# A change to a kernel

A Trainium2 kernel in Tile for eight cores. Each change is traced through the code before it is run; then its result is given, and at the end why.

## The inputs

From the reference program:

~~~python
D_MODEL = 1024
BATCH = 1
SEQ = 512
DEPTH = 1
FOX_HEADS = 8
FOX_HEAD_DIM = 64
FOX_WIDTH = FOX_HEADS * FOX_HEAD_DIM
Q_BLOCK = 128
SSD_HEADS = 8
SSD_HEAD_DIM = 64
SSD_WIDTH = SSD_HEADS * SSD_HEAD_DIM
SSD_GROUPS = 2
SSD_STATE = 64
SSD_CONV = 4
SSD_CHUNK = 128
SSD_CONV_DIM = SSD_WIDTH + 2 * SSD_GROUPS * SSD_STATE
S5_GROUP = 16
S5_WIDTH = 512
S5_GROUPS = S5_WIDTH // S5_GROUP
S5_STATE = 64
D_FF = 2816
FFN_CONV = 3
N_BRANCH = 3
BRANCH_WIDTH = 512
ALPHA = (2 * DEPTH) ** 0.25
BETA = (8 * DEPTH) ** -0.25
LN_EPS = 1e-5
RMS_EPS = 1e-5
D_IN_PROJ = 3 * FOX_WIDTH + FOX_HEADS + SSD_WIDTH + SSD_CONV_DIM + SSD_HEADS + S5_WIDTH + N_BRANCH * D_MODEL
kernel_name = "fox_ssd_s5_gated_hybrid_deepnorm"
_first_inputs = setup_float32
_narrow_inputs = setup_float32
~~~

The reference program's inputs, by name, type and shape, before any split over the cores:

~~~text
x: bfloat16 [1, 512, 1024]
w_in: bfloat16 [1, 1024, 6416]
fox_f_bias: bfloat16 [1, 8]
ssd_conv_w: bfloat16 [1, 4, 768]
ssd_conv_b: bfloat16 [1, 768]
ssd_dt_bias: bfloat16 [1, 8]
ssd_a_log: bfloat16 [1, 8]
ssd_d: bfloat16 [1, 8]
ssd_norm_w: bfloat16 [1, 512]
s5_a_re: bfloat16 [1, 32, 64]
s5_a_im: bfloat16 [1, 32, 64]
s5_b_re: bfloat16 [1, 32, 64, 16]
s5_b_im: bfloat16 [1, 32, 64, 16]
s5_c_re: bfloat16 [1, 32, 16, 64]
s5_c_im: bfloat16 [1, 32, 16, 64]
s5_log_step: bfloat16 [1, 32]
s5_d: bfloat16 [1, 512]
s5_w_glu: bfloat16 [1, 512, 512]
s5_b_glu: bfloat16 [1, 512]
w_branch: bfloat16 [1, 3, 512, 1024]
b_gate: bfloat16 [1, 3, 1024]
w_out: bfloat16 [1, 1024, 1024]
ln1_g: bfloat16 [1, 1024]
ln1_b: bfloat16 [1, 1024]
ffn_w_up: bfloat16 [1, 1024, 5632]
ffn_conv_w: bfloat16 [1, 3, 5632]
ffn_conv_b: bfloat16 [1, 5632]
ffn_w_down: bfloat16 [1, 2816, 1024]
ln2_g: bfloat16 [1, 1024]
ln2_b: bfloat16 [1, 1024]
~~~

## The kernel

This version passes the check below. Parts that the changes do not touch are left out, as marked.

~~~python
import math
import ml_dtypes
import numpy as np
import concourse.bass as bass
from concourse import mybir
F32 = mybir.dt.float32
BF = mybir.dt.bfloat16
A = mybir.AluOpType
AF = mybir.ActivationFunctionType
AX = mybir.AxisListType
ALL8 = ("core_a", "core_b", "hbm")
GROUPS = [list(range(8))]
O_Q, O_K, O_V, O_F, O_Z, O_X, O_DT, O_U, O_G = 0, 512, 1024, 1536, 1544, 2056, 2824, 2832, 3344
DFF = 2816
ALPHA = 2.0 ** 0.25
MAGIC = 12582912.0
def input_shard_spec():
    return {
        "fox_f_bias": (None, ALL8),
        "ssd_dt_bias": (None, ALL8),
        "ssd_a_log": (None, ALL8),
        "ssd_d": (None, ALL8),
# ... lines 23 to 34 left out
def _const_table():
# ... lines 36 to 38 left out
    mask_q = np.where(p[None, :] > p[:, None], 1e30, 0.0)
    pair = np.where((p[:, None] % 64) == (p[None, :] % 64), 0.5, 0.0)
    dvec = np.tile(np.arange(9), (128, 1))
    cvec = np.tile(np.arange(64), (128, 1))
    sgn = np.where(p < 64, 1.0, -1.0)[:, None]
    gmask = np.stack([(p // 16 == g) for g in range(4)], 1)
# ... lines 45 to 50 left out
def kernel(tc, ins, outs):
    nc = tc.nc
    V, S, G, T, Y = nc.vector, nc.scalar, nc.gpsimd, nc.tensor, nc.sync
    out = outs[0][0]
    x, w_in = ins["x"][0], ins["w_in"][0]
    pid = nc.partition_id()
# ... lines 57 to 59 left out
    import contextlib
    st = contextlib.ExitStack()
    with st:
        sb = st.enter_context(tc.sbuf_pool(name="sb", bufs=1))
        pp = st.enter_context(tc.psum_pool(name="pp", bufs=8))
        W32 = {"cum", "cfb", "ab", "th", "th2", "zt", "sz", "yg", "yr", "ax", "ax1",
               "yr2", "angt", "ang", "bt1", "bt2", "ct1", "ct2", "r1", "r2", "gs", "h1", "h2", "sinc", "sp", "am",
               "e0", "e1", "e2", "e3", "lg0", "lg1", "lg2", "lg3", "sg0", "sg1", "sg2",
               "fs00", "fs01", "fs10", "fs11", "fs20", "fs21"}
        W16 = {"mt0", "mt1", "mt2", "mt3", "pb0", "pb1", "pb2", "pb3", "pts0", "pts1", "pts2", "pts3", "xh1", "xh2", "sq",
               "mg0", "mg1", "mg2", "x1t", "ob", "vT", "eya", "eyb", "xbb", "tgl0", "tgl1", "tgl2", "tgl3"}
        TAGS = {"xs": "big_a", "ro": "big_a", "ncm": "big_b", "rx": "big_b"}
        def tl(shape, dt, name):
            if name in W32:
                return sb.tile(shape, dt, name=name, tag="w32", bufs=14)
            if name in W16:
                return sb.tile(shape, dt, name=name, tag="w16", bufs=8)
            if name in TAGS:
                return sb.tile(shape, dt, name=name, tag=TAGS[name])
            return sb.tile(shape, dt, name=name)
        def ps(dt=F32, n=512):
            return pp.tile([128, n], dt, name="ps", tag="ps", bufs=6)
        def acc():
            return pp.tile([128, 512], F32, name="acc", tag="acc", bufs=2)
        xs = tl([128, 4, 1024], BF, "xs")
        xr = x.rearrange("(b p) d -> p b d", p=128)
        ct = tl([128, table.shape[1]], BF, "ct")
        s5p = tl([128, 12], BF, "s5p")
        b1 = tl([128, 4, 16], BF, "b1")
        b2 = tl([128, 4, 16], BF, "b2")
        cn1 = tl([64, 2, 64], BF, "cn1")
        cn2 = tl([64, 2, 64], BF, "cn2")
        w3 = w_in.rearrange("(k p) c -> p k c", p=128)
        w_fd2 = tl([128, 8, 2], BF, "w_fd2")
        wall = sb.tile([128, 8, 8, 128], BF, name="wall", tag="big16a")
        w_uc, w_xb, w_qk, w_vz, w_fd = [wall[:, i] for i in range(5)]
        w_g = [wall[:, 5 + r] for r in range(3)]
        grp = pid // 4
        colb = tl([128, 21], BF, "colb")
        brow = tl([1, 192], BF, "brow")
        m8 = tl([128, 8], F32, "m8")
        cw = ins["ssd_conv_w"][0].rearrange("k c -> c k")
        cb = ins["ssd_conv_b"]
        one = lambda n: ins[n][0].rearrange("(c o) -> c o", o=1)
        def wcol(q, dst, off, n=64):
            q.dma_start(out=dst, in_=w3[:, :, bass.ds(off, n)])
        V.memset(colb[:], 0.0)
        with nc.allow_non_contiguous_dma(reason="small parameters"):
            S.dma_start(out=ct[:], in_=ctab[:, :])
            G.dma_start(out=s5p[:, 8:12], in_=ins["s5_log_step"][0].partition_broadcast(128))
            Y.dma_start(out=xs[:, 0, :], in_=xr[:, 0, :])
            Y.dma_start(out=xs[:, 1, :], in_=xr[:, 1, :])
            for h in range(2):
                sl = slice(64 * h, 64 * h + 64)
                S.dma_start(out=s5p[sl, 0:4], in_=ins["s5_a_re"][0].rearrange("g n -> n g"))
                S.dma_start(out=s5p[sl, 4:8], in_=ins["s5_a_im"][0].rearrange("g n -> n g"))
            Y.dma_start(out=xs[:, 2, :], in_=xr[:, 2, :])
            Y.dma_start(out=xs[:, 3, :], in_=xr[:, 3, :])
            S.dma_start(out=w_fd2[:, :, 0:1], in_=w3[:, :, bass.ds(O_F + pid, 1)])
            S.dma_start(out=w_fd2[:, :, 1:2], in_=w3[:, :, bass.ds(O_DT + pid, 1)])
            G.dma_start(out=colb[0:64, 0:1], in_=ins["fox_f_bias"][0].partition_broadcast(64))
            G.dma_start(out=colb[64:128, 0:1], in_=ins["ssd_dt_bias"][0].partition_broadcast(64))
            G.dma_start(out=colb[:, 1:2], in_=ins["ssd_a_log"][0].partition_broadcast(128))
            G.dma_start(out=colb[0:64, 9:13], in_=cw[bass.ds(pid * 64, 64), :])
            G.dma_start(out=colb[64:128, 9:13], in_=cw[bass.ds(512 + grp * 64, 64), :])
            G.dma_start(out=colb[64:128, 13:17], in_=cw[bass.ds(640 + grp * 64, 64), :])
            wcol(Y, w_xb[:, :, 0:64], O_X + pid * 64)
            wcol(Y, w_xb[:, :, 64:128], O_X + 512 + grp * 64)
            for h in range(2):
                sl = slice(64 * h, 64 * h + 64)
                o = slice(64 - 64 * h, 128 - 64 * h)
                Y.dma_start(out=b1[sl], in_=ins["s5_b_re" if h == 0 else "s5_b_im"][0].rearrange("g n h -> n g h"))
                Y.dma_start(out=b2[o], in_=ins["s5_b_re" if h == 0 else "s5_b_im"][0].rearrange("g n h -> n g h"))
            for i, nm in enumerate(("s5_c_re", "s5_c_im")):
                Y.dma_start(out=cn1[:, i, :], in_=ins[nm][0].rearrange("g h n -> (g h) n"))
                Y.dma_start(out=cn2[:, 1 - i, :], in_=ins[nm][0].rearrange("g h n -> (g h) n"))
            wcol(Y, w_uc[:, :, 0:64], O_U + pid * 64)
            wcol(Y, w_uc[:, :, 64:128], O_X + 640 + grp * 64)
            wcol(Y, w_qk[:, :, 0:64], O_Q + pid * 64)
            wcol(Y, w_qk[:, :, 64:128], O_K + pid * 64)
            wcol(Y, w_vz[:, :, 0:64], O_V + pid * 64)
            wcol(Y, w_vz[:, :, 64:128], O_Z + pid * 64)
            G.dma_start(out=brow[:, 0:64], in_=cb[:, bass.ds(pid * 64, 64)])
            G.dma_start(out=brow[:, 64:128], in_=cb[:, bass.ds(512 + grp * 64, 64)])
            G.dma_start(out=brow[:, 128:192], in_=cb[:, bass.ds(640 + grp * 64, 64)])
            G.dma_start(out=colb[0:64, 5:6], in_=one("s5_d"))
            G.dma_start(out=colb[64:128, 2:3], in_=ins["ssd_d"][0].partition_broadcast(64))
            for r in range(3):
# ... lines 148 to 153 left out
        Y.dma_start(out=wg[:], in_=ins["s5_w_glu"][0].rearrange("(q a) c -> q a c", a=4))
        wab = tl([128, 3, 4, 128], BF, "wab")
        Y.dma_start(out=wab[:], in_=ins["w_branch"][0].rearrange("b (q a) c -> q b a c", a=4))
        wo = tl([128, 8, 1024], BF, "wo")
        Y.dma_start(out=wo[:], in_=ins["w_out"][0].rearrange("(k p) c -> p k c", p=128))
# ... lines 159 to 162 left out
        for i, nm in enumerate(("ln1_g", "ln1_b", "ln2_g", "ln2_b")):
# ... lines 164 to 166 left out
        MS = (128, 128, 96)
# ... lines 168 to 175 left out
        def load_down(m, wt):
            wdt[m] = sb.tile([128, 8, 1024], BF, name=f"wd{m}", tag=("wd0", "big16a", "big16b")[m])
            with tc.issue_after(wt.ins):
                G.dma_start(out=wdt[m][0:MS[m]], in_=wdv[128 * m:128 * m + MS[m]])
        def cst(i):
            return ct[:, offs[i][0]:offs[i][1]]
        idb, mask_t, mask_q, pairb, dvec, cvec, sgnb, nsgnb, gmaskb = [cst(i) for i in range(9)]
        onesr = tl([128, 512], F32, "onesr")
        V.memset(onesr[:], 1.0)
        oneb = tl([128, 512], BF, "oneb")
        V.memset(oneb[:], 1.0)
        nhalf = tl([128, 4], F32, "nhalf")
        V.memset(nhalf[:], -0.5)
        nega = tl([128, 1], F32, "nega")
        V.memset(nega[:], -1.0)
        eps = tl([128, 1], F32, "eps")
        V.memset(eps[:], 1e-5)
        ca = tl([128, 4 * 592], BF, "ca")
        V.memset(ca[:], 0.0)
        bbp = tl([128, 4 * 80], BF, "bbp")
# ... lines 196 to 200 left out
        V.tensor_copy(sg6[:], ct[:, offs[6][0]:offs[8][1]])
        sgn, nsgn, gmask = sg6[:, 0:1], sg6[:, 1:2], sg6[:, 2:6]
        lam = tl([128, 4], F32, "lam")
        V.tensor_scalar(lam[:], s5p[:, 0:4], -1e-4, None, op0=A.min)
        aim = tl([128, 4], F32, "aim")
        V.tensor_copy(aim[:], s5p[:, 4:8])
        step = tl([128, 4], F32, "step")
        S.activation(step[:], s5p[:, 8:12], AF.Exp)
# ... lines 209 to 213 left out
        V.tensor_tensor(tmp_m[:], lr[:].unsqueeze(2).to_broadcast([128, 4, 9]), dv_b, op=A.mult)
        S.activation(mag[:], tmp_m[:], AF.Exp)
        def frac(dst, src, tmp):
            V.tensor_scalar(tmp, src, MAGIC, MAGIC, op0=A.add, op1=A.subtract)
            V.tensor_tensor(dst, src, tmp, op=A.subtract)
# ... lines 219 to 225 left out
        ang = tl([128, 2, 292], F32, "ang")
# ... lines 227 to 232 left out
        V.tensor_scalar(ang[:, 0, :], ang[:, 1, :], 0.25, None, op0=A.add)
        frac(ang[:], ang[:], angt[:])
        xtg = sb.tile([128, 16, 512], BF, name="xtg", tag="big16b")
        xT = xtg[:, 0:8, :]
        tg = xtg[0:64, 8:16, :].rearrange("p (g y) l -> p g (y l)", g=4)
        for b in range(4):
            tp = ps(BF, 1024)
            for k in range(8):
                T.transpose(tp[:, k * 128:k * 128 + 128], xs[:, b, k * 128:k * 128 + 128], idb)
            tv = tp[:].rearrange("p (k r) -> p k r", k=8)
            V.tensor_copy(xT[:, 0:4, b * 128:b * 128 + 128], tv[:, 0:4, :])
            S.copy(xT[:, 4:8, b * 128:b * 128 + 128], tv[:, 4:8, :])
        cs = tl([128, 2, 292], F32, "cs")
        S.activation(cs[:], ang[:], AF.Sin, scale=6.283185)
        COS, SIN = cs[:, 0, 36:292], cs[:, 1, 36:292]
        def proj(w):
            o = ps()
            for k in range(8):
                T.matmul(o[:], lhsT=w[:, k, :], rhs=xT[:, k, :], start=(k == 0), stop=(k == 7))
            return o
        V.tensor_copy(w_fd[:, :, 0:64], w_fd2[:, :, 0:1].to_broadcast([128, 8, 64]))
        V.tensor_copy(w_fd[:, :, 64:128], w_fd2[:, :, 1:2].to_broadcast([128, 8, 64]))
        fd = proj(w_fd)
        sb0 = tl([128, 1], F32, "sb0")
        V.tensor_scalar(sb0[:], colb[:, 0:1], nsgn, None, op0=A.mult)
        na = tl([128, 1], F32, "na")
        S.activation(na[:], colb[:, 1:2], AF.Exp)
        V.tensor_scalar(na[:], na[:], -1.0, None, op0=A.mult)
        sp = tl([128, 512], F32, "sp")
        S.activation(sp[:], fd[:], AF.Softplus, scale=nsgn, bias=sb0[:])
        PQ = tl([128, 2, 4, 9], F32, "PQ")
        V.tensor_tensor(PQ[:], cs[:, :, 0:36].rearrange("p t (g d) -> p t g d", g=4),
                        mag[:].unsqueeze(1).to_broadcast([128, 2, 4, 9]), op=A.mult)
        k4 = tl([128, 8, 4], F32, "k4")
# ... lines 267 to 271 left out
        V.tensor_tensor(den, t0, t1, op=A.add)
# ... lines 273 to 275 left out
        V.tensor_tensor(t0, t0, t1, op=A.add)
        V.tensor_tensor(kre, t0, den, op=A.mult)
        V.tensor_tensor(t2, q1, lam[:], op=A.mult)
        V.tensor_tensor(t3, nre, aim[:], op=A.mult)
        V.tensor_tensor(t2, t2, t3, op=A.subtract)
        V.tensor_tensor(kim, t2, den, op=A.mult)
# ... lines 282 to 285 left out
        dgc = tl([128, 4, 64], BF, "dgc")
        V.tensor_tensor(dgx[:], idb.unsqueeze(1).to_broadcast([128, 4, 128]),
                        colb[:, 9:13].unsqueeze(2).to_broadcast([128, 4, 128]), op=A.mult)
        V.tensor_tensor(dgc[64:128], idb[64:128, 64:128].unsqueeze(1).to_broadcast([64, 4, 64]),
                        colb[64:128, 13:17].unsqueeze(2).to_broadcast([64, 4, 64]), op=A.mult)
        cum = tl([128, 512], F32, "cum")
        V.tensor_tensor_scan(cum[:], onesr[:], sp[:], 0.0, op0=A.mult, op1=A.add)
        cfb = tl([128, 512], F32, "cfb")
        ab = tl([128, 512], F32, "ab")
        for h in range(2):
            sl = slice(64 * h, 64 * h + 64)
            V.tensor_scalar(ab[sl], cum[64:128], na[64:128], None, op0=A.mult)
            V.tensor_scalar(cfb[sl], cum[0:64], -1.0, None, op0=A.mult)
        uc = proj(w_uc)
        ucb = tl([128, 512], BF, "ucb")
        S.copy(ucb[:], uc[:])
        u = ucb[0:64]
        b2s = tl([128, 4, 16], F32, "b2s")
        V.tensor_scalar(b2s[:], b2[:], nsgn, None, op0=A.mult)
        kre_b = kre.unsqueeze(2).to_broadcast([128, 4, 16])
        kim_b = kim.unsqueeze(2).to_broadcast([128, 4, 16])
        bb = tl([128, 2, 4, 16], F32, "bb")
# ... lines 308 to 315 left out
        bad = tl([128, 8, 4, 16], BF, "bad")
        bt1 = tl([128, 8, 4, 16], F32, "bt1")
        bt2 = tl([128, 8, 4, 16], F32, "bt2")
        def dgh(ap):
            return ap.rearrange("p g d -> p d g")[:, 0:8, :].unsqueeze(3).to_broadcast([128, 8, 4, 16])
        def bgh(ap):
            return ap.unsqueeze(1).to_broadcast([128, 8, 4, 16])
        V.tensor_tensor(bt1[:], dgh(PQ[:, 0]), bgh(bb[:, 0]), op=A.mult)
        V.tensor_tensor(bt2[:], dgh(PQ[:, 1]), bgh(bb[:, 1]), op=A.mult)
        V.tensor_tensor(bad[:], bt1[:], bt2[:], op=A.add)
        def conv(lhs, src, m, b0):
            o = ps()
            T.matmul(o[0:m, :], lhsT=lhs[:, 3, :], rhs=src, start=True, stop=False, skip_group_check=True)
            for k in (1, 2, 3):
                T.matmul(o[0:m, k:512], lhsT=lhs[:, 3 - k, :], rhs=src[:, 0:512 - k], start=False, stop=False,
                         skip_group_check=True)
            T.matmul(o[0:m, :], lhsT=brow[0:1, b0:b0 + m], rhs=oneb[0:1, :], start=False, stop=True, skip_group_check=True)
            return o
        cx = conv(dgx, xbb[:], 128, 0)
        qk = proj(w_qk)
        cc = conv(dgc[64:128], ucb[64:128], 64, 128)
        cps = ps(BF, 1024)
        T.transpose(cps[:, 0:64], cn1[:].rearrange("p t n -> p (t n)"), idb[0:64, 0:64])
        T.transpose(cps[:, 64:128], cn2[:].rearrange("p t n -> p (t n)"), idb[0:64, 0:64])
        c12 = tl([128, 2, 64], F32, "c12")
# ... lines 341 to 344 left out
        for (dst, i) in ((ct1, 0), (ct2, 1)):
            V.tensor_tensor(dst[:], PQ[:, i].unsqueeze(3).to_broadcast([128, 4, 9, 16]),
                            c12[:, i].rearrange("p (g h) -> p g h", g=4).unsqueeze(2).to_broadcast([128, 4, 9, 16]),
                            op=A.mult)
        cav = ca[:].rearrange("p (g x) -> p g x", x=592)[:, :, 0:576].rearrange("p g (d k) -> p g d k", k=64)
        V.tensor_tensor(cav[:, :, :, 0:16], ct1[:], ct2[:], op=A.add)
        th = tl([128, 512], F32, "th")
        th2 = tl([128, 512], F32, "th2")
        S.activation(th[:], cx[:], AF.Tanh, scale=0.5)
        S.activation(th2[0:64], cc[0:64, :], AF.Tanh, scale=0.5)
        tps = ps(BF, 1024)
        for d in range(8):
            T.transpose(tps[0:64, d * 128:d * 128 + 128], bad[:, d].rearrange("p g h -> p (g h)"), idb)
        for g in range(4):
            if g % 2:
                S.activation(tg[:, g, :], tps[0:64, :], AF.Copy, scale=gmask[0:64, g:g + 1])
            else:
                V.tensor_scalar(tg[:, g, :], tps[0:64, :], gmask[0:64, g:g + 1], None, op0=A.mult)
        qT = tl([64, 512], BF, "qT")
        kT = tl([64, 512], BF, "kT")
        S.activation(qT[:], qk[0:64, :], AF.Copy, scale=-0.125)
        S.copy(kT[:], qk[64:128, :])
        cp = ps()
        for b in range(4):
            T.matmul(cp[:, b:b + 1], lhsT=ab[64:65, b * 128:b * 128 + 128], rhs=onesr[64:65, 0:1], start=True, stop=True)
            T.matmul(cp[:, 4 + b:5 + b], lhsT=sp[64:65, b * 128:b * 128 + 128], rhs=onesr[64:65, 0:1], start=True, stop=True)
        u3 = u.rearrange("p (c j) -> p c j", j=8)
        xps = ps()
        for g in range(4):
            for j in range(8):
                d = 7 - j
                T.matmul(xps[:, g * 64:g * 64 + 64], lhsT=tg[:, g, d * 128:d * 128 + 128], rhs=u3[:, :, j],
                         start=(j == 0), stop=(j == 7))
        def CA(g, d0, d1=None):
            d1 = d0 + 1 if d1 is None else d1
            return ca[:, g * 576 + d0 * 64:g * 576 + d1 * 64]
# ... lines 381 to 388 left out
        r1 = tl([128, 256], F32, "r1")
# ... lines 390 to 408 left out
        vz = proj(w_vz)
        yps = acc()
        y3 = yps[0:64, :].rearrange("p (c j) -> p c j", j=8)
        for d in range(8):
            T.matmul(y3[:, :, d:8], lhsT=kt[:, d, :], rhs=u3[:, :, 0:8 - d], start=(d == 0), stop=False, skip_group_check=True)
        for g in range(4):
            for j in range(8):
                T.matmul(y3[:, :, j], lhsT=CA(g, j + 1), rhs=hp[:, g, :], start=False, stop=(g == 3 and j == 7),
                         skip_group_check=True)
        c2 = tl([64, 512], BF, "c2")
        bm2 = tl([64, 512], BF, "bm2")
        xs2 = tl([64, 512], BF, "xs2")
        V.scalar_tensor_tensor(bm2[:], th[64:128], 1.0, cx[64:128, :], op0=A.add, op1=A.mult)
        V.scalar_tensor_tensor(c2[:], th2[0:64], 1.0, cc[0:64, :], op0=A.add, op1=A.mult)
        V.scalar_tensor_tensor(xs2[:], th[0:64], 1.0, cx[0:64, :], op0=A.add, op1=A.mult)
        sc = tl([128, 8], F32, "sc")
        V.tensor_scalar(sc[:, 0:4], cp[:, 0:4], -1.0, None, op0=A.mult)
        V.tensor_scalar(sc[:, 4:8], cp[:, 4:8], 0.125, None, op0=A.mult)
# ... lines 427 to 437 left out
        vT = tl([64, 512], BF, "vT")
        S.copy(vT[:], vz[0:64, :])
        zt = tl([128, 512], F32, "zt")
        sz = tl([128, 512], F32, "sz")
        S.activation(zt[64:128], vz[64:128, :], AF.Tanh, scale=0.5)
        V.scalar_tensor_tensor(sz[64:128], zt[64:128], 1.0, vz[64:128, :], op0=A.add, op1=A.mult)
        ncm = tl([128, 4, 512], F32, "ncm")
        for i in range(1, 4):
            G.tensor_copy(ncm[:, i, 0:128 * i], cfb[:, 0:128 * i])
        for i in range(4):
            G.tensor_tensor(ncm[:, i, 128 * i:128 * i + 128], cfb[:, 128 * i:128 * i + 128], mask_q, op=A.add)
        gy = tl([64, 512], BF, "gy")
        S.activation(gy[:], yps[0:64, :], AF.Gelu_apprx_tanh)
        PAT = dict(repeat="R (p a) f -> S (R p) a f", sizes={"a": 4})
# ... lines 452 to 460 left out
        vn = tl([128, 4, 64], BF, "vn")
        S.copy(vn[:], vps[:, 0:256].rearrange("p (b c) -> p b c", b=4))
        dsk = tl([64, 64], BF, "dsk")
        dsc = tl([128, 1], F32, "dsc")
        V.tensor_copy(dsc[0:64], colb[64:128, 2:3])
        V.tensor_scalar(dsk[:], idb[0:64, 0:64], dsc[0:64], 0.5, op0=A.mult, op1=A.mult)
# ... lines 467 to 492 left out
        ya = acc()
        for i in range(4):
            n = 128 * (i + 1)
            sp_i = ps()
            T.matmul(sp_i[:, 0:n], lhsT=qT[:, i * 128:i * 128 + 128], rhs=kT[:, 0:n], start=True, stop=True)
            lg = tl([128, 512], F32, f"lg{i}")
            mn = tl([128, 1], F32, f"mn{i}")
            V.tensor_tensor_reduce(lg[:, 0:n], sp_i[:, 0:n], ncm[:, i, 0:n], 1.0, 3.0e38, op0=A.add, op1=A.min, accum_out=mn[:])
            pb = tl([128, 512], BF, f"pb{i}")
            rs = tl([128, 1], F32, f"rs{i}")
            S.activation(pb[:, 0:n], lg[:, 0:n], AF.Exp, scale=-1.0, bias=mn[:], accum_out=rs[:])
# ... lines 504 to 514 left out
            for j in range(i + 1):
                T.matmul(ya[0:64, i * 128:i * 128 + 128], lhsT=vn[:, j, :], rhs=pts[:, j * 128:j * 128 + 128],
                         start=(j == 0), stop=(j == i))
# ... lines 518 to 520 left out
        rsr = tl([128, 4], F32, "rsr")
        V.tensor_tensor(rsm[:], rss[:].rearrange("p r b -> p b r"), m8[:].unsqueeze(1).to_broadcast([128, 4, 8]), op=A.mult)
        V.tensor_reduce(rsr[:], rsm[:], axis=AX.X, op=A.add)
        V.tensor_scalar(rsr[:], rsr[:], 1.0 / 256, 4e-5, op0=A.mult, op1=A.add)
        G.tensor_tensor(rsr[:], rsr[:], nhalf[:], op=A.pow)
        rsx = tl([128, 4, 64], BF, "rsx")
# ... lines 527 to 540 left out
        hb = tl([128, 7], F32, "hb")
        V.tensor_scalar(hb[:, 0:3], colb[:, 6:9], 0.5, None, op0=A.mult)
        V.tensor_scalar(hb[:, 3:7], colb[:, 17:21], 0.5, None, op0=A.mult)
        tgt = []
        for r in range(3):
            gp = proj(w_g[r])
            t = tl([128, 512], BF, f"tgate{r}")
            S.activation(t[:], gp[:], AF.Tanh, scale=0.5, bias=hb[:, r:r + 1])
            tgt.append(t)
        eyc = tl([128, 4, 512], BF, "eyc")
        for a in range(4):
# ... lines 552 to 556 left out
            S.activation(tgl[:], gl[:], AF.Tanh, scale=0.5, bias=hb[:, 3 + a:4 + a])
# ... lines 558 to 562 left out
        V.tensor_scalar(wab[:, 2], wab[:, 2], 0.5, None, op0=A.mult)
# ... lines 564 to 597 left out
        V.scalar_tensor_tensor(yr[:], mo[:], 0.5, ax[:], op0=A.mult, op1=A.add)
        def layernorm(src, gi, dst, tag):
            bs = tl([128, 6], F32, f"bs{tag}")
            mv = tl([128, 4], F32, f"mv{tag}")
# ... lines 602 to 673 left out
~~~

## The check

Each version is built for the chip and then run in the instruction-level simulator with its race detector on. The run must end, and the outputs must be finite and agree with the reference within bounds. A version can fail by a data race, a semaphore race, a deadlock, NaN or inf, wrong values, a read of memory that it has not written, or a refusal by the build. The simulator fills memory that was never written with NaN and refuses most reads of bytes that still belong to an earlier tile. Tile gives a tile its slot at its first write; tiles of one tag take their slots in the order in which the code first writes them, while other ready work may be reordered; a deadlock over slots is found when the kernel is built.

## Change 1, to the kernel above

~~~diff
--- before.py
+++ after.py
@@ -59,7 +59,9 @@
     mtab = nc.inline_tensor((np.arange(8)[:, None] // 4 == np.arange(8)[None, :] // 4).astype(np.float32), name="mtab")
     import contextlib
     st = contextlib.ExitStack()
+    ET = mybir.EngineType
     with st:
+        st.enter_context(tc.manual_schedule(engines={ET.PE, ET.Activation}))
         sb = st.enter_context(tc.sbuf_pool(name="sb", bufs=1))
         pp = st.enter_context(tc.psum_pool(name="pp", bufs=8))
         W32 = {"cum", "cfb", "ab", "th", "th2", "zt", "sz", "yg", "yr", "ax", "ax1",
@@ -84,19 +86,18 @@
         xs = tl([128, 4, 1024], BF, "xs")
         xr = x.rearrange("(b p) d -> p b d", p=128)
         ct = tl([128, table.shape[1]], BF, "ct")
-        s5p = tl([128, 12], BF, "s5p")
+        ls = tl([128, 4], BF, "ls")
+        sar = tl([4, 2, 2, 64], BF, "sar")
         b1 = tl([128, 4, 16], BF, "b1")
-        b2 = tl([128, 4, 16], BF, "b2")
         cn1 = tl([64, 2, 64], BF, "cn1")
-        cn2 = tl([64, 2, 64], BF, "cn2")
         w3 = w_in.rearrange("(k p) c -> p k c", p=128)
-        w_fd2 = tl([128, 8, 2], BF, "w_fd2")
-        wall = sb.tile([128, 8, 8, 128], BF, name="wall", tag="big16a")
-        w_uc, w_xb, w_qk, w_vz, w_fd = [wall[:, i] for i in range(5)]
-        w_g = [wall[:, 5 + r] for r in range(3)]
+        w_fd = tl([128, 8, 2], BF, "w_fd")
+        wall = sb.tile([128, 7, 8, 128], BF, name="wall", tag="big16a")
+        w_uc, w_xb, w_qk, w_vz = [wall[:, i] for i in range(4)]
+        w_g = [wall[:, 4 + r] for r in range(3)]
         grp = pid // 4
         colb = tl([128, 21], BF, "colb")
-        brow = tl([1, 192], BF, "brow")
+        brow = tl([1, 3, 64], BF, "brow")
         m8 = tl([128, 8], F32, "m8")
         cw = ins["ssd_conv_w"][0].rearrange("k c -> c k")
         cb = ins["ssd_conv_b"]
@@ -106,44 +107,37 @@
         V.memset(colb[:], 0.0)
         with nc.allow_non_contiguous_dma(reason="small parameters"):
             S.dma_start(out=ct[:], in_=ctab[:, :])
-            G.dma_start(out=s5p[:, 8:12], in_=ins["s5_log_step"][0].partition_broadcast(128))
+            G.dma_start(out=ls[:], in_=ins["s5_log_step"][0].partition_broadcast(128))
             Y.dma_start(out=xs[:, 0, :], in_=xr[:, 0, :])
             Y.dma_start(out=xs[:, 1, :], in_=xr[:, 1, :])
-            for h in range(2):
-                sl = slice(64 * h, 64 * h + 64)
-                S.dma_start(out=s5p[sl, 0:4], in_=ins["s5_a_re"][0].rearrange("g n -> n g"))
-                S.dma_start(out=s5p[sl, 4:8], in_=ins["s5_a_im"][0].rearrange("g n -> n g"))
+            for i, nm in enumerate(("s5_a_re", "s5_a_im")):
+                S.dma_start(out=sar[:, i], in_=ins[nm][0].unsqueeze(1).to_broadcast([4, 2, 64]))
+            S.dma_start(out=w_fd[:], in_=w3[:, :, O_F:O_F + 2 * (O_DT - O_F)].rearrange(
+                "p k (t s) -> p k t s", t=2)[:, :, :, bass.ds(pid, 1)])
+            G.dma_start(out=colb[0:64, 0:1], in_=ins["fox_f_bias"][0].partition_broadcast(64))
+            G.dma_start(out=colb[64:128, 0:1], in_=ins["ssd_dt_bias"][0].partition_broadcast(64))
             Y.dma_start(out=xs[:, 2, :], in_=xr[:, 2, :])
             Y.dma_start(out=xs[:, 3, :], in_=xr[:, 3, :])
-            S.dma_start(out=w_fd2[:, :, 0:1], in_=w3[:, :, bass.ds(O_F + pid, 1)])
-            S.dma_start(out=w_fd2[:, :, 1:2], in_=w3[:, :, bass.ds(O_DT + pid, 1)])
-            G.dma_start(out=colb[0:64, 0:1], in_=ins["fox_f_bias"][0].partition_broadcast(64))
-            G.dma_start(out=colb[64:128, 0:1], in_=ins["ssd_dt_bias"][0].partition_broadcast(64))
             G.dma_start(out=colb[:, 1:2], in_=ins["ssd_a_log"][0].partition_broadcast(128))
+            G.dma_start(out=colb[64:128, 13:17], in_=cw[bass.ds(640 + grp * 64, 64), :])
             G.dma_start(out=colb[0:64, 9:13], in_=cw[bass.ds(pid * 64, 64), :])
             G.dma_start(out=colb[64:128, 9:13], in_=cw[bass.ds(512 + grp * 64, 64), :])
-            G.dma_start(out=colb[64:128, 13:17], in_=cw[bass.ds(640 + grp * 64, 64), :])
+            wcol(Y, w_uc[:, :, 0:64], O_U + pid * 64)
+            wcol(Y, w_uc[:, :, 64:128], O_X + 640 + grp * 64)
             wcol(Y, w_xb[:, :, 0:64], O_X + pid * 64)
             wcol(Y, w_xb[:, :, 64:128], O_X + 512 + grp * 64)
-            for h in range(2):
-                sl = slice(64 * h, 64 * h + 64)
-                o = slice(64 - 64 * h, 128 - 64 * h)
-                Y.dma_start(out=b1[sl], in_=ins["s5_b_re" if h == 0 else "s5_b_im"][0].rearrange("g n h -> n g h"))
-                Y.dma_start(out=b2[o], in_=ins["s5_b_re" if h == 0 else "s5_b_im"][0].rearrange("g n h -> n g h"))
+            for i, nm in enumerate(("s5_b_re", "s5_b_im")):
+                G.dma_start(out=b1[64 * i:64 * i + 64], in_=ins[nm][0].rearrange("g n h -> n g h"))
+            G.dma_start(out=brow[:, 0, :], in_=cb[:, bass.ds(pid * 64, 64)])
+            G.dma_start(out=brow[:, 1:3, :], in_=cb[:, 512:768].rearrange("o (t s) -> o t s", t=2)[:, :, bass.ds(grp * 64, 64)])
+            wcol(Y, w_qk[:, :, 0:64], O_Q + pid * 64)
+            wcol(Y, w_qk[:, :, 64:128], O_K + pid * 64)
             for i, nm in enumerate(("s5_c_re", "s5_c_im")):
                 Y.dma_start(out=cn1[:, i, :], in_=ins[nm][0].rearrange("g h n -> (g h) n"))
-                Y.dma_start(out=cn2[:, 1 - i, :], in_=ins[nm][0].rearrange("g h n -> (g h) n"))
-            wcol(Y, w_uc[:, :, 0:64], O_U + pid * 64)
-            wcol(Y, w_uc[:, :, 64:128], O_X + 640 + grp * 64)
-            wcol(Y, w_qk[:, :, 0:64], O_Q + pid * 64)
-            wcol(Y, w_qk[:, :, 64:128], O_K + pid * 64)
             wcol(Y, w_vz[:, :, 0:64], O_V + pid * 64)
             wcol(Y, w_vz[:, :, 64:128], O_Z + pid * 64)
-            G.dma_start(out=brow[:, 0:64], in_=cb[:, bass.ds(pid * 64, 64)])
-            G.dma_start(out=brow[:, 64:128], in_=cb[:, bass.ds(512 + grp * 64, 64)])
-            G.dma_start(out=brow[:, 128:192], in_=cb[:, bass.ds(640 + grp * 64, 64)])
             G.dma_start(out=colb[0:64, 5:6], in_=one("s5_d"))
-            G.dma_start(out=colb[64:128, 2:3], in_=ins["ssd_d"][0].partition_broadcast(64))
+            G.dma_start(out=colb[0:64, 2:3], in_=ins["ssd_d"][0].partition_broadcast(64))
             for r in range(3):
                 wcol(Y, w_g[r], O_G + r * 1024 + pid * 128, 128)
             Y.dma_start(out=colb[:, 6:9], in_=ins["b_gate"][0].rearrange("r d -> d r"))
@@ -180,10 +174,15 @@
         def cst(i):
             return ct[:, offs[i][0]:offs[i][1]]
         idb, mask_t, mask_q, pairb, dvec, cvec, sgnb, nsgnb, gmaskb = [cst(i) for i in range(9)]
+        oneb = tl([128, 512], BF, "oneb")
+        V.memset(oneb[:], 1.0)
         onesr = tl([128, 512], F32, "onesr")
         V.memset(onesr[:], 1.0)
-        oneb = tl([128, 512], BF, "oneb")
-        V.memset(oneb[:], 1.0)
+        def keep_warm(n):
+            wps = ps()
+            for _ in range(n):
+                T.matmul(wps[:], lhsT=oneb[:, 0:128], rhs=oneb[:], start=True, stop=True)
+        keep_warm(5)
         nhalf = tl([128, 4], F32, "nhalf")
         V.memset(nhalf[:], -0.5)
         nega = tl([128, 1], F32, "nega")
@@ -191,7 +190,7 @@
         eps = tl([128, 1], F32, "eps")
         V.memset(eps[:], 1e-5)
         ca = tl([128, 4 * 592], BF, "ca")
-        V.memset(ca[:], 0.0)
+        G.memset(ca[:], 0.0)
         bbp = tl([128, 4 * 80], BF, "bbp")
         V.memset(bbp[:], 0.0)
         dec = tl([128, 4, 64], F32, "dec")
@@ -200,12 +199,27 @@
         sg6 = tl([128, 6], F32, "sg6")
         V.tensor_copy(sg6[:], ct[:, offs[6][0]:offs[8][1]])
         sgn, nsgn, gmask = sg6[:, 0:1], sg6[:, 1:2], sg6[:, 2:6]
+        xtg = sb.tile([128, 16, 512], BF, name="xtg", tag="big16b")
+        xT = xtg[:, 0:8, :]
+        tg = xtg[0:64, 8:16, :].rearrange("p (g y) l -> p g (y l)", g=4)
+        def xt_block(b):
+            tp = ps(BF, 1024)
+            for k in range(8):
+                T.transpose(tp[:, k * 128:k * 128 + 128], xs[:, b, k * 128:k * 128 + 128], idb)
+            tv = tp[:].rearrange("p (k r) -> p k r", k=8)
+            V.tensor_copy(xT[:, 0:4, b * 128:b * 128 + 128], tv[:, 0:4, :])
+            S.copy(xT[:, 4:8, b * 128:b * 128 + 128], tv[:, 4:8, :])
+        step = tl([128, 4], F32, "step")
+        S.activation(step[:], ls[:], AF.Exp)
+        xt_block(0)
+        sps = ps(BF, 1024)
+        for i in range(2):
+            T.transpose(sps[:, 4 * i:4 * i + 4], sar[:, i].rearrange("g t n -> g (t n)"), idb[0:4, 0:4])
+        xt_block(1)
         lam = tl([128, 4], F32, "lam")
-        V.tensor_scalar(lam[:], s5p[:, 0:4], -1e-4, None, op0=A.min)
+        V.tensor_scalar(lam[:], sps[:, 0:4], -1e-4, None, op0=A.min)
         aim = tl([128, 4], F32, "aim")
-        V.tensor_copy(aim[:], s5p[:, 4:8])
-        step = tl([128, 4], F32, "step")
-        S.activation(step[:], s5p[:, 8:12], AF.Exp)
+        V.tensor_copy(aim[:], sps[:, 4:8])
         lr = tl([128, 4], F32, "lr")
         V.tensor_tensor(lr[:], lam[:], step[:], op=A.mult)
         mag = tl([128, 4, 9], F32, "mag")
@@ -213,6 +227,10 @@
         dv_b = dvec.unsqueeze(1).to_broadcast([128, 4, 9])
         V.tensor_tensor(tmp_m[:], lr[:].unsqueeze(2).to_broadcast([128, 4, 9]), dv_b, op=A.mult)
         S.activation(mag[:], tmp_m[:], AF.Exp)
+        na = tl([128, 1], F32, "na")
+        S.activation(na[:], colb[:, 1:2], AF.Exp)
+        xt_block(2)
+        xt_block(3)
         def frac(dst, src, tmp):
             V.tensor_scalar(tmp, src, MAGIC, MAGIC, op0=A.add, op1=A.subtract)
             V.tensor_tensor(dst, src, tmp, op=A.subtract)
@@ -232,34 +250,41 @@
                         cvec.unsqueeze(1).to_broadcast([128, 4, 64]), op=A.mult)
         V.tensor_scalar(ang[:, 0, :], ang[:, 1, :], 0.25, None, op0=A.add)
         frac(ang[:], ang[:], angt[:])
-        xtg = sb.tile([128, 16, 512], BF, name="xtg", tag="big16b")
-        xT = xtg[:, 0:8, :]
-        tg = xtg[0:64, 8:16, :].rearrange("p (g y) l -> p g (y l)", g=4)
-        for b in range(4):
-            tp = ps(BF, 1024)
-            for k in range(8):
-                T.transpose(tp[:, k * 128:k * 128 + 128], xs[:, b, k * 128:k * 128 + 128], idb)
-            tv = tp[:].rearrange("p (k r) -> p k r", k=8)
-            V.tensor_copy(xT[:, 0:4, b * 128:b * 128 + 128], tv[:, 0:4, :])
-            S.copy(xT[:, 4:8, b * 128:b * 128 + 128], tv[:, 4:8, :])
-        cs = tl([128, 2, 292], F32, "cs")
-        S.activation(cs[:], ang[:], AF.Sin, scale=6.283185)
-        COS, SIN = cs[:, 0, 36:292], cs[:, 1, 36:292]
         def proj(w):
             o = ps()
             for k in range(8):
                 T.matmul(o[:], lhsT=w[:, k, :], rhs=xT[:, k, :], start=(k == 0), stop=(k == 7))
             return o
-        V.tensor_copy(w_fd[:, :, 0:64], w_fd2[:, :, 0:1].to_broadcast([128, 8, 64]))
-        V.tensor_copy(w_fd[:, :, 64:128], w_fd2[:, :, 1:2].to_broadcast([128, 8, 64]))
-        fd = proj(w_fd)
+        fd = ps()
+        for k in range(8):
+            T.matmul(fd[:], lhsT=w_fd[:, k, :].unsqueeze(2).to_broadcast([128, 2, 64]), rhs=xT[:, k, :], start=(k == 0), stop=(k == 7))
         sb0 = tl([128, 1], F32, "sb0")
         V.tensor_scalar(sb0[:], colb[:, 0:1], nsgn, None, op0=A.mult)
-        na = tl([128, 1], F32, "na")
-        S.activation(na[:], colb[:, 1:2], AF.Exp)
         V.tensor_scalar(na[:], na[:], -1.0, None, op0=A.mult)
         sp = tl([128, 512], F32, "sp")
         S.activation(sp[:], fd[:], AF.Softplus, scale=nsgn, bias=sb0[:])
+        junk = tl([1, 2], F32, "junk")
+        S.activation(junk[:], nhalf[0:1, 0:2], AF.Silu)
+        cs = tl([128, 2, 292], F32, "cs")
+        S.activation(cs[:], ang[:], AF.Sin, scale=6.283185)
+        COS, SIN = cs[:, 0, 36:292], cs[:, 1, 36:292]
+        uc = proj(w_uc)
+        ucb = tl([128, 512], BF, "ucb")
+        S.copy(ucb[:], uc[:])
+        u = ucb[0:64]
+        cum = tl([128, 512], F32, "cum")
+        V.tensor_tensor_scan(cum[:], onesr[:], sp[:], 0.0, op0=A.mult, op1=A.add)
+        cfb = tl([128, 512], F32, "cfb")
+        ab = tl([128, 512], F32, "ab")
+        for h in range(2):
+            sl = slice(64 * h, 64 * h + 64)
+            V.tensor_scalar(ab[sl], cum[64:128], na[64:128], None, op0=A.mult)
+            V.tensor_scalar(cfb[sl], cum[0:64], -1.0, None, op0=A.mult)
+        ncm = tl([128, 4, 512], F32, "ncm")
+        for i in range(1, 4):
+            G.tensor_copy(ncm[:, i, 0:128 * i], cfb[:, 0:128 * i])
+        for i in range(4):
+            G.tensor_tensor(ncm[:, i, 128 * i:128 * i + 128], cfb[:, 128 * i:128 * i + 128], mask_q, op=A.add)
         PQ = tl([128, 2, 4, 9], F32, "PQ")
         V.tensor_tensor(PQ[:], cs[:, :, 0:36].rearrange("p t (g d) -> p t g d", g=4),
                         mag[:].unsqueeze(1).to_broadcast([128, 2, 4, 9]), op=A.mult)
@@ -288,20 +313,9 @@
                         colb[:, 9:13].unsqueeze(2).to_broadcast([128, 4, 128]), op=A.mult)
         V.tensor_tensor(dgc[64:128], idb[64:128, 64:128].unsqueeze(1).to_broadcast([64, 4, 64]),
                         colb[64:128, 13:17].unsqueeze(2).to_broadcast([64, 4, 64]), op=A.mult)
-        cum = tl([128, 512], F32, "cum")
-        V.tensor_tensor_scan(cum[:], onesr[:], sp[:], 0.0, op0=A.mult, op1=A.add)
-        cfb = tl([128, 512], F32, "cfb")
-        ab = tl([128, 512], F32, "ab")
-        for h in range(2):
-            sl = slice(64 * h, 64 * h + 64)
-            V.tensor_scalar(ab[sl], cum[64:128], na[64:128], None, op0=A.mult)
-            V.tensor_scalar(cfb[sl], cum[0:64], -1.0, None, op0=A.mult)
-        uc = proj(w_uc)
-        ucb = tl([128, 512], BF, "ucb")
-        S.copy(ucb[:], uc[:])
-        u = ucb[0:64]
         b2s = tl([128, 4, 16], F32, "b2s")
-        V.tensor_scalar(b2s[:], b2[:], nsgn, None, op0=A.mult)
+        V.tensor_scalar(b2s[0:64], b1[64:128], -1.0, None, op0=A.mult)
+        V.tensor_copy(b2s[64:128], b1[0:64])
         kre_b = kre.unsqueeze(2).to_broadcast([128, 4, 16])
         kim_b = kim.unsqueeze(2).to_broadcast([128, 4, 16])
         bb = tl([128, 2, 4, 16], F32, "bb")
@@ -329,45 +343,78 @@
             for k in (1, 2, 3):
                 T.matmul(o[0:m, k:512], lhsT=lhs[:, 3 - k, :], rhs=src[:, 0:512 - k], start=False, stop=False,
                          skip_group_check=True)
-            T.matmul(o[0:m, :], lhsT=brow[0:1, b0:b0 + m], rhs=oneb[0:1, :], start=False, stop=True, skip_group_check=True)
+            T.matmul(o[0:m, :], lhsT=brow[0:1, b0:b0 + m // 64, :].rearrange("o t c -> o (t c)"), rhs=oneb[0:1, :], start=False, stop=True, skip_group_check=True)
             return o
+        cc = conv(dgc[64:128], ucb[64:128], 64, 2)
+        qk = proj(w_qk)
+        c2 = tl([64, 512], BF, "c2")
+        bm2 = tl([64, 512], BF, "bm2")
+        xs2 = tl([64, 512], BF, "xs2")
+        S.activation(c2[:], cc[0:64, :], AF.Silu)
         cx = conv(dgx, xbb[:], 128, 0)
-        qk = proj(w_qk)
-        cc = conv(dgc[64:128], ucb[64:128], 64, 128)
+        qT = tl([64, 512], BF, "qT")
+        kT = tl([64, 512], BF, "kT")
+        S.activation(qT[:], qk[0:64, :], AF.Copy, scale=-0.125)
+        V.tensor_copy(kT[:], qk[64:128, :])
+        S.activation(xs2[:], cx[0:64, :], AF.Silu)
+        S.activation(bm2[:], cx[64:128, :], AF.Silu)
+        vz = proj(w_vz)
+        sz = tl([128, 512], F32, "sz")
+        S.activation(sz[64:128], vz[64:128, :], AF.Silu)
+        vT = tl([64, 512], BF, "vT")
+        V.tensor_copy(vT[:], vz[0:64, :])
         cps = ps(BF, 1024)
         T.transpose(cps[:, 0:64], cn1[:].rearrange("p t n -> p (t n)"), idb[0:64, 0:64])
-        T.transpose(cps[:, 64:128], cn2[:].rearrange("p t n -> p (t n)"), idb[0:64, 0:64])
+        T.transpose(cps[0:64, 64:128], cn1[:, 1, :], idb[0:64, 0:64])
+        T.transpose(cps[64:128, 64:128], cn1[:, 0, :], idb[0:64, 0:64])
         c12 = tl([128, 2, 64], F32, "c12")
         V.tensor_scalar(c12[:, 0], cps[:, 0:64], sgn, None, op0=A.mult)
         V.tensor_scalar(c12[:, 1], cps[:, 64:128], -1.0, None, op0=A.mult)
         ct1 = tl([128, 4, 9, 16], F32, "ct1")
         ct2 = tl([128, 4, 9, 16], F32, "ct2")
         for (dst, i) in ((ct1, 0), (ct2, 1)):
-            V.tensor_tensor(dst[:], PQ[:, i].unsqueeze(3).to_broadcast([128, 4, 9, 16]),
+            G.tensor_tensor(dst[:], PQ[:, i].unsqueeze(3).to_broadcast([128, 4, 9, 16]),
                             c12[:, i].rearrange("p (g h) -> p g h", g=4).unsqueeze(2).to_broadcast([128, 4, 9, 16]),
                             op=A.mult)
         cav = ca[:].rearrange("p (g x) -> p g x", x=592)[:, :, 0:576].rearrange("p g (d k) -> p g d k", k=64)
         V.tensor_tensor(cav[:, :, :, 0:16], ct1[:], ct2[:], op=A.add)
-        th = tl([128, 512], F32, "th")
-        th2 = tl([128, 512], F32, "th2")
-        S.activation(th[:], cx[:], AF.Tanh, scale=0.5)
-        S.activation(th2[0:64], cc[0:64, :], AF.Tanh, scale=0.5)
-        tps = ps(BF, 1024)
-        for d in range(8):
-            T.transpose(tps[0:64, d * 128:d * 128 + 128], bad[:, d].rearrange("p g h -> p (g h)"), idb)
-        for g in range(4):
-            if g % 2:
-                S.activation(tg[:, g, :], tps[0:64, :], AF.Copy, scale=gmask[0:64, g:g + 1])
-            else:
-                V.tensor_scalar(tg[:, g, :], tps[0:64, :], gmask[0:64, g:g + 1], None, op0=A.mult)
-        qT = tl([64, 512], BF, "qT")
-        kT = tl([64, 512], BF, "kT")
-        S.activation(qT[:], qk[0:64, :], AF.Copy, scale=-0.125)
-        S.copy(kT[:], qk[64:128, :])
         cp = ps()
         for b in range(4):
             T.matmul(cp[:, b:b + 1], lhsT=ab[64:65, b * 128:b * 128 + 128], rhs=onesr[64:65, 0:1], start=True, stop=True)
             T.matmul(cp[:, 4 + b:5 + b], lhsT=sp[64:65, b * 128:b * 128 + 128], rhs=onesr[64:65, 0:1], start=True, stop=True)
+        sc = tl([128, 8], F32, "sc")
+        V.tensor_scalar(sc[:, 0:4], cp[:, 0:4], -1.0, None, op0=A.mult)
+        V.tensor_copy(sc[:, 4:8], cp[:, 4:8])
+        tps = ps(BF, 1024)
+        for d in range(8):
+            T.transpose(tps[0:64, d * 128:d * 128 + 128], bad[:, d].rearrange("p g h -> p (g h)"), idb)
+        tsb = tl([64, 1024], BF, "tsb")
+        S.copy(tsb[:], tps[0:64, :])
+        for g in range(4):
+            V.tensor_scalar(tg[:, g, :], tsb[:], gmask[0:64, g:g + 1], None, op0=A.mult)
+        hb = tl([128, 7], F32, "hb")
+        V.tensor_scalar(hb[:, 0:3], colb[:, 6:9], 0.5, None, op0=A.mult)
+        V.tensor_scalar(hb[:, 3:7], colb[:, 17:21], 0.5, None, op0=A.mult)
+        tgt = []
+        def gate(r):
+            gp = proj(w_g[r])
+            t = tl([128, 512], BF, f"tgate{r}")
+            S.activation(t[:], gp[:], AF.Tanh, scale=0.5, bias=hb[:, r:r + 1])
+            tgt.append(t)
+        lgs, pbs, rss_ = [], [], []
+        for i in range(4):
+            n = 128 * (i + 1)
+            sp_i = ps()
+            T.matmul(sp_i[:, 0:n], lhsT=qT[:, i * 128:i * 128 + 128], rhs=kT[:, 0:n], start=True, stop=True)
+            lg = tl([128, 512], F32, f"lg{i}")
+            mn = tl([128, 1], F32, f"mn{i}")
+            V.tensor_tensor_reduce(lg[:, 0:n], sp_i[:, 0:n], ncm[:, i, 0:n], 1.0, 3.0e38, op0=A.add, op1=A.min, accum_out=mn[:])
+            pb = tl([128, 512], BF, f"pb{i}")
+            rs = tl([128, 1], F32, f"rs{i}")
+            S.activation(pb[:, 0:n], lg[:, 0:n], AF.Exp, scale=-1.0, bias=mn[:], accum_out=rs[:])
+            pbs.append(pb)
+            rss_.append(rs)
+        gate(0)
         u3 = u.rearrange("p (c j) -> p c j", j=8)
         xps = ps()
         for g in range(4):
@@ -406,7 +453,6 @@
         V.tensor_tensor(h2[64:128], gs[0:64], sinc[0:64], op=A.mult)
         V.tensor_tensor(hp[:, :, 1:64], h1[:].rearrange("p (g c) -> p g c", g=4)[:, :, 0:63],
                         h2[:].rearrange("p (g c) -> p g c", g=4)[:, :, 0:63], op=A.add)
-        vz = proj(w_vz)
         yps = acc()
         y3 = yps[0:64, :].rearrange("p (c j) -> p c j", j=8)
         for d in range(8):
@@ -415,15 +461,6 @@
             for j in range(8):
                 T.matmul(y3[:, :, j], lhsT=CA(g, j + 1), rhs=hp[:, g, :], start=False, stop=(g == 3 and j == 7),
                          skip_group_check=True)
-        c2 = tl([64, 512], BF, "c2")
-        bm2 = tl([64, 512], BF, "bm2")
-        xs2 = tl([64, 512], BF, "xs2")
-        V.scalar_tensor_tensor(bm2[:], th[64:128], 1.0, cx[64:128, :], op0=A.add, op1=A.mult)
-        V.scalar_tensor_tensor(c2[:], th2[0:64], 1.0, cc[0:64, :], op0=A.add, op1=A.mult)
-        V.scalar_tensor_tensor(xs2[:], th[0:64], 1.0, cx[0:64, :], op0=A.add, op1=A.mult)
-        sc = tl([128, 8], F32, "sc")
-        V.tensor_scalar(sc[:, 0:4], cp[:, 0:4], -1.0, None, op0=A.mult)
-        V.tensor_scalar(sc[:, 4:8], cp[:, 4:8], 0.125, None, op0=A.mult)
         am = tl([128, 4, 128], F32, "am")
         V.tensor_tensor(am[:], ab[:].rearrange("p (b l) -> p b l", b=4),
                         mask_t.unsqueeze(1).to_broadcast([128, 4, 128]), op=A.add)
@@ -435,19 +472,12 @@
             if j < 3:
                 S.activation(e[:, 128:n], ab[:, j * 128 + 128:512], AF.Exp, bias=sc[:, j:j + 1])
             es.append(e)
-        vT = tl([64, 512], BF, "vT")
-        S.copy(vT[:], vz[0:64, :])
-        zt = tl([128, 512], F32, "zt")
-        sz = tl([128, 512], F32, "sz")
-        S.activation(zt[64:128], vz[64:128, :], AF.Tanh, scale=0.5)
-        V.scalar_tensor_tensor(sz[64:128], zt[64:128], 1.0, vz[64:128, :], op0=A.add, op1=A.mult)
-        ncm = tl([128, 4, 512], F32, "ncm")
-        for i in range(1, 4):
-            G.tensor_copy(ncm[:, i, 0:128 * i], cfb[:, 0:128 * i])
-        for i in range(4):
-            G.tensor_tensor(ncm[:, i, 128 * i:128 * i + 128], cfb[:, 128 * i:128 * i + 128], mask_q, op=A.add)
         gy = tl([64, 512], BF, "gy")
-        S.activation(gy[:], yps[0:64, :], AF.Gelu_apprx_tanh)
+        g1 = tl([64, 512], F32, "r1")
+        S.activation(g1[:], yps[0:64, :], AF.Square, scale=0.044715 ** 0.5)
+        V.scalar_tensor_tensor(g1[:], g1[:], 1.0, yps[0:64, :], op0=A.add, op1=A.mult)
+        S.activation(g1[:], g1[:], AF.Tanh, scale=(2 / math.pi) ** 0.5)
+        V.scalar_tensor_tensor(gy[:], g1[:], 1.0, yps[0:64, :], op0=A.add, op1=A.mult)
         PAT = dict(repeat="R (p a) f -> S (R p) a f", sizes={"a": 4})
         rgy = tl([128, 4, 512], BF, "rgy")
         vps = ps(BF, 1024)
@@ -461,9 +491,9 @@
         vn = tl([128, 4, 64], BF, "vn")
         S.copy(vn[:], vps[:, 0:256].rearrange("p (b c) -> p b c", b=4))
         dsk = tl([64, 64], BF, "dsk")
-        dsc = tl([128, 1], F32, "dsc")
-        V.tensor_copy(dsc[0:64], colb[64:128, 2:3])
-        V.tensor_scalar(dsk[:], idb[0:64, 0:64], dsc[0:64], 0.5, op0=A.mult, op1=A.mult)
+        dsc = tl([64, 1], F32, "dsc")
+        V.tensor_copy(dsc[:], colb[0:64, 2:3])
+        V.tensor_scalar(dsk[:], idb[0:64, 0:64], dsc[:], None, op0=A.mult)
         ys = acc()
         T.matmul(ys[64:128, :], lhsT=dsk[:], rhs=xs2[:], start=True, stop=False, skip_group_check=True)
         for j in range(4):
@@ -490,17 +520,15 @@
         with tc.collective(replica_groups=GROUPS, shared_outs=[rss[:]], sems=1) as c:
             i0 = c.remote_dma_broadcast_einops(rss[:], ssr[:], remote_sem=c.sems[0], repeat="R p f -> S p R f")
             c.wait_inc(c.sems[0], i0, acquire=[rss[:]])
+        def pv(ya, i, pts):
+            for j in range(i + 1):
+                T.matmul(ya[0:64, i * 128:i * 128 + 128], lhsT=vn[:, j, :], rhs=pts[:, j * 128:j * 128 + 128],
+                         start=(j == 0), stop=(j == i))
+        gate(1)
         ya = acc()
         for i in range(4):
             n = 128 * (i + 1)
-            sp_i = ps()
-            T.matmul(sp_i[:, 0:n], lhsT=qT[:, i * 128:i * 128 + 128], rhs=kT[:, 0:n], start=True, stop=True)
-            lg = tl([128, 512], F32, f"lg{i}")
-            mn = tl([128, 1], F32, f"mn{i}")
-            V.tensor_tensor_reduce(lg[:, 0:n], sp_i[:, 0:n], ncm[:, i, 0:n], 1.0, 3.0e38, op0=A.add, op1=A.min, accum_out=mn[:])
-            pb = tl([128, 512], BF, f"pb{i}")
-            rs = tl([128, 1], F32, f"rs{i}")
-            S.activation(pb[:, 0:n], lg[:, 0:n], AF.Exp, scale=-1.0, bias=mn[:], accum_out=rs[:])
+            pb, rs = pbs[i], rss_[i]
             V.reciprocal(rs[:], rs[:])
             dg = tl([128, 128], BF, f"dg{i}")
             V.tensor_scalar(dg[:], idb, rs[:], None, op0=A.mult)
@@ -512,17 +540,19 @@
                 S.copy(pts[:, 0:n], pt[:, 0:n])
             else:
                 V.tensor_copy(pts[:, 0:n], pt[:, 0:n])
-            for j in range(i + 1):
-                T.matmul(ya[0:64, i * 128:i * 128 + 128], lhsT=vn[:, j, :], rhs=pts[:, j * 128:j * 128 + 128],
-                         start=(j == 0), stop=(j == i))
+            if i > 0:
+                pv(ya, i - 1, ptl)
+            ptl = pts
+        pv(ya, 3, ptl)
         eya = tl([64, 512], BF, "eya")
         V.tensor_copy(eya[:], ya[0:64, :])
         rsm = tl([128, 4, 8], F32, "rsm")
         rsr = tl([128, 4], F32, "rsr")
         V.tensor_tensor(rsm[:], rss[:].rearrange("p r b -> p b r"), m8[:].unsqueeze(1).to_broadcast([128, 4, 8]), op=A.mult)
         V.tensor_reduce(rsr[:], rsm[:], axis=AX.X, op=A.add)
-        V.tensor_scalar(rsr[:], rsr[:], 1.0 / 256, 4e-5, op0=A.mult, op1=A.add)
+        V.tensor_scalar(rsr[:], rsr[:], 1.0 / 256, 1e-5, op0=A.mult, op1=A.add)
         G.tensor_tensor(rsr[:], rsr[:], nhalf[:], op=A.pow)
+        gate(2)
         rsx = tl([128, 4, 64], BF, "rsx")
         V.tensor_copy(rsx[:], rsr[:].unsqueeze(2).to_broadcast([128, 4, 64]))
         nwc = tl([128, 1], F32, "nwc")
@@ -538,15 +568,6 @@
             inc = [c.remote_dma_broadcast_einops(rb[r][:], srcs[r], remote_sem=c.sems[r], **PAT) for r in range(2)]
             for r in range(2):
                 wt = c.wait_inc(c.sems[r], inc[r], acquire=[rb[r][:]])
-        hb = tl([128, 7], F32, "hb")
-        V.tensor_scalar(hb[:, 0:3], colb[:, 6:9], 0.5, None, op0=A.mult)
-        V.tensor_scalar(hb[:, 3:7], colb[:, 17:21], 0.5, None, op0=A.mult)
-        tgt = []
-        for r in range(3):
-            gp = proj(w_g[r])
-            t = tl([128, 512], BF, f"tgate{r}")
-            S.activation(t[:], gp[:], AF.Tanh, scale=0.5, bias=hb[:, r:r + 1])
-            tgt.append(t)
         eyc = tl([128, 4, 512], BF, "eyc")
         for a in range(4):
             gl = ps()
@@ -554,13 +575,13 @@
                 T.matmul(gl[:], lhsT=wg[:, k, :].rearrange("p (q a) -> p a q", a=4)[:, a, :], rhs=rgy[:, k, :],
                          start=(k == 0), stop=(k == 3))
             tgl = tl([128, 512], BF, f"tgl{a}")
-            S.activation(tgl[:], gl[:], AF.Tanh, scale=0.5, bias=hb[:, 3 + a:4 + a])
+            S.activation(tgl[:], gl[:], AF.Tanh, scale=0.25, bias=hb[:, 3 + a:4 + a])
             V.scalar_tensor_tensor(eyc[:, a, :], tgl[:], 1.0, rgy[:, a, :], op0=A.add, op1=A.mult)
         with tc.issue_after(wt.ins):
             for h in range(2):
                 G.dma_start(out=wu[:, :, 352 * h:352 * h + 352], in_=wu3[:, :, bass.ds(DFF * h + pid * 352, 352)])
         load_down(0, wt)
-        V.tensor_scalar(wab[:, 2], wab[:, 2], 0.5, None, op0=A.mult)
+        V.tensor_scalar(wab[:, 2], wab[:, 2], 0.25, None, op0=A.mult)
         srcr = [rb[0], rb[1], eyc]
         mg = tl([128, 8, 64], BF, "mg")
         mt_ = []
~~~

### Trace

1. Hunks in order.
 - `manual_schedule(engines={ET.PE, ET.Activation})`: TensorE and ScalarE keep code order.
 - Tiles: `s5p` becomes `ls` and `sar`; `b2`, `cn2`, `w_fd2` go; `w_fd` is [128,8,2]; `wall` has 7 slabs; `brow` is [1,3,64].
 - Loads: new access patterns for `sar`, `w_fd`, `brow`; `ssd_d` goes to `colb[0:64, 2:3]`.
 - `keep_warm(5)` on a `ps` tile; `ca` is zeroed on GpSimd.
 - `xt_block`s move earlier; `sps` is a new `ps` tile; `na` Exp, `cs`, `uc`, `cum` and `ncm` move.
 - `b2s` is built from `b1`; `cps` is filled from `cn1`.
 - Silu replaces Tanh plus multiply; `tsb` is new; `hb`, the gates and the `lg`/`pb` loop move up.
 - `gy` is built by hand in a second tile named `r1`; constants 0.125, 0.5, 4e-5 and 0.5 change; `pv` runs one trip late.

2. Weight loads. `O_F:O_F + 2 * (O_DT - O_F)` is 1536 to 4112, inside 6416 columns; with t=2 each half is 1288 wide. `bass.ds(pid, 1)` gives columns 1536+pid and 2824+pid, the two old columns, last at pid 7: 1543 and 2831. The source is [128,8,2,1] against `w_fd[:]` [128,8,2]: the same 2048 elements, one trailing unit dimension. Whether the builder insists on equal rank is not on the page and the Trainium skill does not say; this stays an open risk. `brow[:, 1:3, :]`: 512:768 in halves of 128, slice grp*64, gives 512+64grp and 640+64grp, as before. `conv` takes `b0:b0 + m // 64`: (0, m=128) gives rows 0 and 1; (2, m=64) gives row 2. That matches the old 0:128 and 128:192.

3. `fd`: is the operand legal? `w_fd[:, k, :].unsqueeze(2).to_broadcast([128, 2, 64])` has element steps 1 and 0 along the partition, 128 columns, with dim 0 the partitions. Columns 0 to 63 carry the forget weight and 64 to 127 the dt weight, exactly what the two removed copies stored. A bf16 SBUF stationary operand of 128 columns is in range.

4. `sar`. Each half is [4,2,64] with the 64 states repeated; the transpose takes [4,128] with `idb[0:4, 0:4]` into `sps[:, 4*i:4*i+4]`. For i=1 the output starts at byte 8 with four bf16 elements, so pairs fill aligned words, as the Trainium skill's PSUM page requires of a 2-byte transpose. Partition n and 64+n both get a[g,n], as in the two DMAs dropped. `lam` and `aim` take one PSUM input each. `ls` is filled by its own DMA before `step`.

5. `b2s`. Formerly b2 held im on 0:64 and re on 64:128, times `nsgn`, which is -1 on the lower half: (-im, +re). Now `b2s[0:64]` = -b1[64:128] = -im and `b2s[64:128]` = b1[0:64] = re. Identical.

6. `cps`. Old `cn2[:, 0]` was im and `cn2[:, 1]` re, so transposed rows 0:64 were im and 64:128 re. The new pair writes `cn1[:, 1]` to rows 0:64 and `cn1[:, 0]` to rows 64:128. Could these two writes collide in one bank? Both contract over partitions 0:64, the same row tile; only the column tile differs, which may share a bank. All 128 rows of columns 64:128 are written before `c12` reads them.

7. Silu scales. (tanh(x/2)+1)x is 2·silu(x), so `c2`, `bm2`, `xs2` and `sz` halve. The SSD product carried 8 and was corrected by 0.125; now `sc[:, 4:8]` is a plain copy. The skip carried 2 and 0.5 in `dsk`; now 1. `sz` doubled yg, so its mean square was fourfold and eps was 4e-5; now 1e-5. What lines 467 to 492 do with them is left out; the constants agree for both printed paths.

8. `gy`. Square with scale 0.044715^0.5 gives 0.044715y²; plus 1, times y; tanh at sqrt(2/pi); plus 1, times y: 2·gelu. Who pays the factor 2? `gl` is linear in `rgy`, so 0.5 becomes 0.25; `eyc` is then 4·sigmoid·gelu, and `wab[:, 2]` goes from 0.5 to 0.25. Each vector op has one PSUM input. The reused name `r1` takes another w32 slot, [64,512] fp32 being 2048 B, below `ang`'s 2336 B.

9. Slots in PSUM. Does fixed order on PE and ACT close a cycle over six `ps` buffers? In code order: wps (no reader), tp0, sps, tp1, tp2, tp3, fd, uc. wps frees after its own five matmuls; `sps` waits for `lam` and `aim`, which need no later PE or ACT work beyond the earlier `sar` transposes. Middle: cc, qk, cx, vz, cps, cp, tps; each evacuation is written before the next few allocations. Last: sp_i read by its reduce, then gate(0), xps. No tile's final reader sits after a seventh allocation among the printed ones. `acc` has two: yps, ys, then ya; yps's last reader, the `gy` op, is written before ya.

10. Slots in w16 (8). xbb, vT, then pb0 to pb3 live long. At most four stay held through the SSD section, leaving four for vT and the mt tiles; vT's users precede. In the loop, i=0: pts0; i=1: pts1 while pts0 awaits `pv(ya, 0, ...)`; each pb is used up in its own trip. At i=3 pts2 and pts3 are live, with pb0 to pb2 gone. The left-out mt lines could hold all four, and that would still make eight with pb0 to pb3.

11. Slots in w32 (14). After `ab`: sp, ab, cfb, bt1, bt2, then sz, ct1, ct2; cfb dies at `ncm`, sp at `cp`, and each lg at its Exp. Persistent across the h and e sections are ab and sz, then am and e0 to e3, with sinc, r1, r2, gs, h1, h2: under 14. The Exp that frees lg0 precedes all later ACT work, so fixed order helps here.

12. `pv` delay and accumulation. Column group i is completed before group i+1's start clears bits in the bank; cleared bits leave data in place. After the loop `pv(ya, 3, ptl)` uses pts3. All four blocks are written before `eya`.

13. Moved reads. `junk` reads `nhalf` after its memset. `ncm` needs `cfb`, written just above. `hb` reads `colb` after its loads, of which columns 17:21 are in left-out lines. `keep_warm` reads `oneb`, memset directly above. GpSimd's `ct1` and `ct2` read `PQ` and `c12`, both SBUF. `dsc` reads `colb[0:64, 2:3]`, the rows now loaded.

14. Space: `tsb` adds 2048 B; `b2` (128 B), `cn2` (256 B) and small tiles go; `big16a` keeps 16 KiB through `wd1`. Growth is under 2 KiB, and the total cannot be formed.

15. Forecast: no printed line yields a wrong number, an unwritten read or a cycle. The riskiest access is the `w_fd` load with its extra unit dimension; its element count and columns are right. A build refusal there is the leading alternative, a slot deadlock through left-out lines the next. A pass is expected.

Verdict before the run: it passes the check (chance of passing: 70 in 100).

### Result

The version was refused by the build.

~~~text
AssertionError: matmul: the stationary operand (lhsT) lowers to [[16, 128], [1, 2], [0, 64]], which must be a [K, M] pattern with exactly one free dimension (got 3 dims including the partition dim); slice or rearrange lhsT so its free dims merge (the compiler back end: "RHS AP can only have one free dimension")
~~~

## Why change 1 failed

Another version passed the same check. Against the failing version (the hunks that bear on the fault; 2 others are left out):

~~~diff
--- before.py
+++ after.py
@@ -255,9 +255,10 @@
             for k in range(8):
                 T.matmul(o[:], lhsT=w[:, k, :], rhs=xT[:, k, :], start=(k == 0), stop=(k == 7))
             return o
-        fd = ps()
-        for k in range(8):
-            T.matmul(fd[:], lhsT=w_fd[:, k, :].unsqueeze(2).to_broadcast([128, 2, 64]), rhs=xT[:, k, :], start=(k == 0), stop=(k == 7))
+        w_fdr = tl([128, 8, 128], BF, "w_fdr")
+        for i in range(2):
+            V.tensor_copy(w_fdr[:, :, 64 * i:64 * i + 64], w_fd[:, :, i:i + 1].to_broadcast([128, 8, 64]))
+        fd = proj(w_fdr)
         sb0 = tl([128, 1], F32, "sb0")
         V.tensor_scalar(sb0[:], colb[:, 0:1], nsgn, None, op0=A.mult)
         V.tensor_scalar(na[:], na[:], -1.0, None, op0=A.mult)
~~~

The message names the stationary operand of a matmul and gives its lowered pattern: `[[16, 128], [1, 2], [0, 64]]`. It comes from the new line `lhsT=w_fd[:, k, :].unsqueeze(2).to_broadcast([128, 2, 64])`.

`w_fd` is [128, 8, 2], so one partition's row is 8 * 2 = 16 elements, which is the 16 of the partition dimension. The slice leaves two elements at step 1, and the broadcast adds 64 repeats at step 0. Two dimensions with counts above 1, as here, merge only if the outer step equals the inner step times the inner count. Here that product is 0 * 64 = 0 and the outer step is 1, so both stay. The operand then has two free dimensions. The rule, stated by the message, is that lhsT must be a [K, M] pattern with exactly one free dimension.

The repair writes the repeats out: `w_fdr` is a real [128, 8, 128] tile, filled by two `V.tensor_copy` calls, and `proj(w_fdr)` passes `w[:, k, :]`, which is 128 contiguous columns. That cures the fault, since the operand itself now has the required form.

In the two hunks left out above, the passing version also splits the `w_fd` load into two DMAs and gives `w_fdr` and `tsb` the shared w32 tag. The message asks for neither.

On a chip. The build refuses this version, so no program exists and nothing reaches a chip.

The trace in hindsight. Step 3 went wrong. It quoted the right operand, found "element steps 1 and 0 along the partition, 128 columns", and closed with "a bf16 SBUF stationary operand of 128 columns is in range". It assumed that a column count was enough and never asked how many free dimensions the pattern keeps. Its own steps, 1 with count 2 and 0 with count 64, already show that they cannot merge.

The removed code pointed there: the starting kernel used the broadcast of these weights only as input to `V.tensor_copy(w_fd[:, :, 0:64], ...)`, and gave the matmul a materialised tile. The exact limit is first stated by the message.

Step 15 ranked the `w_fd` load with its extra unit dimension as the likeliest refusal; the message names the matmul. The load stands earlier in the code and the message does not name it; whether the later stages of the build would have taken it is not shown.

Step 10's claim that at most four w16 tiles stay held, and step 11's w32 count, were asserted rather than counted. The passing version keeps those tags and adds two names to w32, and it passed.

Step 14's "Growth is under 2 KiB" is false, though it played no part in the refusal. It left out `sar`, which is 2 * 2 * 64 bf16 elements, or 512 B per partition. With `tsb` (2048 B), `ls` (8 B) and `junk` (8 B) added, and `b2` (128 B), `cn2` (256 B) and `s5p` (24 B) gone, the growth is 2168 B before padding.

To carry over. When a change feeds a broadcast or rearranged view straight to a matmul as lhsT, write out its [step, count] list and check that everything after the partition dimension merges into one. A step-0 repeat inside a step-1 dimension with a count above 1 does not.
